# A change to a kernel

A Trainium2 kernel in raw Bass. Each change is traced through the code before it is run; then its result is given, and at the end why.

## The inputs

From the reference program:

~~~python
D_MODEL = 2048
BATCH = 1
SEQ = 256
DEPTH = 1
GRID_W = 64
CTX_LEN = 256
RET_HEADS = 4
RET_DK = 256
RET_DV = 256
GLA_HEADS = 4
GLA_DK = 128
GLA_DV = 256
GLA_LOW_RANK = 16
GLA_GATE_NORM = 16.0
CHUNK = 64
D_FF = ((8 * D_MODEL // 3 + 255) // 256) * 256
ROPE_BASE = 10000.0
EPS = 1e-6
RET_QK = RET_HEADS * RET_DK
RET_VW = RET_HEADS * RET_DV
GLA_KW = GLA_HEADS * GLA_DK
GLA_VW = GLA_HEADS * GLA_DV
SPLIT_SIZES = (RET_QK, RET_VW, GLA_KW, GLA_VW, 2 * GLA_LOW_RANK,
               RET_QK, RET_VW, GLA_KW, GLA_VW, D_MODEL, D_MODEL)
N_CTX_COLS = RET_QK + RET_VW + GLA_KW + GLA_VW + 2 * GLA_LOW_RANK
D_IN = sum(SPLIT_SIZES)
kernel_name = 'hybrid_retention_gla_block'
_drawn_inputs = setup_inputs
def setup_inputs(seed: int = 0) -> dict:
    key = jax.random.key(seed)
    ks = jax.random.split(key, 24)
    f32 = jnp.float32
    def nrm(k, shape, scale):
        return jax.random.normal(k, shape, f32) * scale
    ret_init = np.log(-np.log(1.0 - np.exp(np.linspace(np.log(1.0 / 32), np.log(1.0 / 512), RET_HEADS))))
    ret_decay = jnp.asarray(ret_init, f32)[None, None, :] + nrm(ks[10], (DEPTH, 2, RET_HEADS), 0.05)
    return {
        'x': nrm(ks[0], (BATCH, SEQ, D_MODEL), 1.0),
        'c': nrm(ks[1], (BATCH, D_MODEL), 1.0),
        'ctx': nrm(ks[2], (BATCH, CTX_LEN, D_MODEL), 1.0),
        'c_ctx': nrm(ks[3], (D_MODEL,), 1.0),
        'w_mod': nrm(ks[4], (DEPTH, D_MODEL, 6 * D_MODEL), 0.5 * D_MODEL ** -0.5),
        'b_mod': nrm(ks[5], (DEPTH, 6 * D_MODEL), 0.01),
        'norm_mix_pre': 1.0 + nrm(ks[6], (DEPTH, D_MODEL), 0.05),
        'norm_mix_post': 1.0 + nrm(ks[7], (DEPTH, D_MODEL), 0.05),
        'norm_ffn_pre': 1.0 + nrm(ks[8], (DEPTH, D_MODEL), 0.05),
        'norm_ffn_post': 1.0 + nrm(ks[9], (DEPTH, D_MODEL), 0.05),
        'w_in': nrm(ks[11], (DEPTH, D_MODEL, D_IN), D_MODEL ** -0.5),
        'ret_decay': ret_decay,
        'gla_a_up': nrm(ks[12], (DEPTH, 2, GLA_LOW_RANK, GLA_KW), GLA_LOW_RANK ** -0.5),
        'gla_a_bias': nrm(ks[13], (DEPTH, 2, GLA_KW), 0.01),
        'ret_gn': 1.0 + nrm(ks[14], (DEPTH, RET_VW), 0.05),
        'gla_gn': 1.0 + nrm(ks[15], (DEPTH, GLA_VW), 0.05),
        'w_up_ret': nrm(ks[16], (DEPTH, RET_VW, D_MODEL), RET_VW ** -0.5),
        'w_up_gla': nrm(ks[17], (DEPTH, GLA_VW, D_MODEL), GLA_VW ** -0.5),
        'w_out': nrm(ks[18], (DEPTH, D_MODEL, D_MODEL), D_MODEL ** -0.5),
        'ffn_w_gate': nrm(ks[19], (DEPTH, D_MODEL, D_FF), D_MODEL ** -0.5),
        'ffn_w_up': nrm(ks[20], (DEPTH, D_MODEL, D_FF), D_MODEL ** -0.5),
        'ffn_w_down': nrm(ks[21], (DEPTH, D_FF, D_MODEL), D_FF ** -0.5),
    }
def setup_inputs(seed=0):
    import zlib
    import numpy as np
    out = dict(_drawn_inputs(seed))
    spreads = {}
    factors = {'b_mod': 3.098,
     'norm_mix_post': 3.506,
     'norm_ffn_pre': 2.85,
     'norm_ffn_post': 3.806,
     'gla_a_bias': 8.0,
     'ret_gn': 5.467,
     'gla_gn': 5.275}
    for name, (base, spread) in spreads.items():
        noise = np.random.default_rng([zlib.crc32(name.encode()), seed]).standard_normal(out[name].shape)
        drawn = base * np.exp(spread * noise) if base else spread * noise
        out[name] = __import__('jax').numpy.asarray(drawn.astype(out[name].dtype))
    for name, factor in factors.items():
        out[name] = (out[name] * factor).astype(out[name].dtype)
    return out
~~~

## The kernel

This version passes the check below. Parts that the changes do not touch are left out, as marked.

~~~python
import math
from contextlib import ExitStack
import numpy as np
import concourse.bass as bass
from concourse import mybir
F32 = mybir.dt.float32
F32R = mybir.dt.float32r
U8 = mybir.dt.uint8
ALU = mybir.AluOpType
ACT = mybir.ActivationFunctionType
AX_X = mybir.AxisListType.X
P = 128
D = 2048
KT = D // P
L = 256
MT = L // P
N = 512
RH, RDK = 4, 256
GH, GDK, GDV = 4, 128, 256
LOW = 16
D_FF = ((8 * D // 3 + 255) // 256) * 256
C_RK, C_RV, C_GK, C_GV, C_GA = 0, 1024, 2048, 2560, 3584
C_RQ, C_RG, C_GQ, C_GG, C_GATE_A = 3616, 4640, 5664, 6176, 7200
D_IN = 11296
EPS = 1e-6
GATE_NORM = 16.0
CTX_BLOCKS = C_GA // N
LAT_BLOCKS = (D_IN - C_RQ) // N
FF_BLOCKS = D_FF // N
OUT_BLOCKS = D // N
RAW, SPLIT = 8, 4
MOD_BLOCKS = 8
QUARTERS = 4
LEVELS = [1, 2, 4, 8, 16, 32, 64, 128]
def constants():
    f = np.float32
    n_f = RDK // 4
    inv = (f(10000.0) ** (-np.arange(n_f, dtype=f) / f(n_f))).astype(f)
    t = np.arange(L)
    ang = np.concatenate([(t // 64).astype(f)[:, None] * inv, (t % 64).astype(f)[:, None] * inv], axis=-1)
    rope = np.stack([np.cos(ang), np.sin(ang)], axis=1).astype(f)
    rope = rope.reshape(MT, P, 2, P).transpose(1, 2, 0, 3)
    s = np.arange(L)[:, None]
    before = (s < np.arange(L + 1)[None, :]).astype(f).reshape(MT, P, L + 1).transpose(1, 0, 2)
    after = (s > np.arange(L)[None, :]).astype(f).reshape(MT, P, L).transpose(1, 0, 2)
    i = np.arange(L)[None, :]
    delta = i - s
    dist = np.stack([np.maximum(delta, 0), np.maximum(-delta, 0), i + L - s, L - i + s], axis=0).astype(f)
    dist = dist.reshape(4, MT, P, L).transpose(2, 0, 1, 3)
    a, b = np.arange(P)[:, None], np.arange(P)[None, :]
    mask = np.stack([((a // h != b // h) & (a // (2 * h) == b // (2 * h))) for h in LEVELS[:-1]], axis=1)
    take = np.array([[1, 0], [0, 1], [1, 0], [0, 1]], dtype=f)
    return {"k_ident": np.eye(P, dtype=f), "k_take": take, "k_rope": np.ascontiguousarray(rope),
            "k_before": np.ascontiguousarray(before), "k_after": np.ascontiguousarray(after),
            "k_dist": np.ascontiguousarray(dist),
            "k_mask": np.ascontiguousarray(mask.astype(f))}
def build(nc, x, c, ctx_in, c_ctx, w_mod, b_mod, norm_mix_pre, norm_mix_post, norm_ffn_pre, norm_ffn_post,
# ... lines 58 to 60 left out
    px = nc.dram_tensor("px", (L, D_IN), F32, kind="Internal").ap()
    pc = nc.dram_tensor("pc", (L, C_GA), F32, kind="Internal").ap()
    kwd = nc.dram_tensor("kwd", (2, L, GH * GDK), F32, kind="Internal").ap()
    gwd = nc.dram_tensor("gwd", (2, D), F32, kind="Internal").ap()
    accd = nc.dram_tensor("accd", (3, P, D), F32, kind="Internal").ap()
    hsd = nc.dram_tensor("hsd", (L, D), F32, kind="Internal").ap()
    with ExitStack() as ctx:
        cursor = [(nc.sbuf_base + 31) // 32 * 32]
        def at(name, shape, dt, offset):
            return nc.alloc_sbuf_tensor_at(name, shape, dt, offset=offset)
        def keep(name, shape, dt=F32):
            size = math.prod(shape[1:]) * (4 if dt != mybir.dt.uint8 else 1)
            off = cursor[0]
            cursor[0] += (size + 31) // 32 * 32
            return at(name, shape, dt, off)
        sems = {}
        def S(name):
            if name not in sems:
                sems[name] = ctx.enter_context(nc.semaphore(name))
            return sems[name]
        raw = keep("raw", [P, RAW, 2, N])
        w_hi = keep("w_hi", [P, SPLIT, 2, N], F32R)
        w_lo = keep("w_lo", [P, SPLIT, 2, N], F32R)
# ... lines 84 to 88 left out
        ident = keep("ident", [P, P])
        ones = keep("ones", [P, 1])
        rope = keep("rope", [P, 2, MT, P])
        before = keep("before", [P, MT, L + 1])
        after = keep("after", [P, MT, L])
        rows = keep("rows", [P, P])
        cols = keep("cols", [P, 112])
        cols2 = keep("cols2", [P, 96])
        gw_cols = keep("gw_cols", [P, 2, KT])
        gw_rows = keep("gw_rows", [KT, P])
        csil = keep("csil", [P, 2 * KT])
        c4 = keep("c4", [P, 4, KT], F32R)
        take = keep("take", [4, 2])
        mod_t = keep("mod_t", [P, 32, 2])
        scale1 = keep("scale1", [P, 2, KT])
        mod2 = keep("mod2", [P, 2, KT])
        lg = keep("lg", [P, 2 * RH])
        mask = keep("mask", [P, 7, P], U8)
# ... lines 107 to 115 left out
        K = 1024
        def reg(name, shape, kb, dt=F32):
            return at(name, shape, dt, base + kb * K)
# ... lines 119 to 123 left out
        mask_f = reg("mask_f", [P, 7, P], 88)
        rows2 = reg("rows2", [96, P], 92)
        junk0 = reg("junk0", [P, D], 32)
        mod_row = reg("mod_row", [4, MOD_BLOCKS, N], 64)
        wm = reg("wm", [P, 2, D], 64)
        ga_w = reg("ga_w", [P, KT, 2 * LOW], 80)
        ga_hl = reg("ga_hl", [P, KT, 2, 2 * LOW], 82, F32R)
# ... lines 131 to 181 left out
        ps = ctx.enter_context(nc.psum_tensor("ps", [P, 8, N], F32))
        psf = ps[:, :, :].rearrange("p b n -> p (b n)")
        def bank(b, n=1):
            return psf[:, b * N:(b + n) * N]
        landed = [S(f"raw_landed{j}") for j in range(RAW)]
        w_high, w_low, w_used = S("w_high_ready"), S("w_low_ready"), S("w_slot_used")
# ... lines 188 to 198 left out
        pc_t = pc.rearrange("(m p) n -> p m n", p=P)
        opening = []
        for n in range(MOD_BLOCKS):
            opening += [("mod", n, j) for j in range(8)]
            opening += [("ctx", (n - 3) // 2, e) for e in range(2)] if n in (3, 5, 7) else []
        opening += [("ctx", QUARTERS - 1, e) for e in range(2)]
        mod_end = [opening.index(("mod", n, 7)) for n in range(MOD_BLOCKS)]
        S_CTX = len(opening) - 8
        S_LAT = S_CTX + 8 * CTX_BLOCKS
        S_UP = S_LAT + 8 * LAT_BLOCKS
        S_OUT = S_UP + 8 * OUT_BLOCKS
        S_FFN = S_OUT + 8 * OUT_BLOCKS
        DOWN_SLOTS = D_FF // P // 2
        S_DOWN = S_FFN + 16 * FF_BLOCKS
        def chunk_of(n):
            return n // KT, n % KT
        def late_chunk(p):
            return 8 * (CTX_BLOCKS - 1) + CHUNK_AT.index(p) if p in CHUNK_AT else None
        CHUNK_AT = [0, 2, 4, 6, 9, 11, 13, 15, 17, 19, 22, 24, 26, 28, 30, 31]
        H1_AT = [mod_end[n] + 5 for n in (1, 3, 5)]
        block = ctx.enter_context(nc.Block())
        @block.sync
        def _(sp):
            def slot(s, j, src, k, col):
                if isinstance(s, int):
                    s, j = 0, s + j
                q = j % RAW
                if not isinstance(s, int) or j >= RAW:
                    sp.wait_ge(w_low, s + (j - RAW + 1))
                sp.dma_start(raw[:, q, :, :], src[:, k:k + 2, bass.ds(col, N)]).then_inc(landed[q], 16)
            for r0, v in ((0, c), (16, c_ctx)):
                sp.dma_start(rows[r0:r0 + 16, :], v.rearrange("(r q) -> r q", q=P)).then_inc(S("rows_landed"), 16)
            for place, (kind, n, j) in enumerate(opening):
                if place == RAW:
                    for m in range(4):
                        src = x if m < 2 else ctx_in
                        sp.dma_start(xn[:, m, :], src[(m % 2) * P:(m % 2 + 1) * P, :]).then_inc(S(f"x_landed{m}"), 16)
                if kind == "mod":
                    slot(place, 0, w_mod_k, 2 * j, (n % 2) * D + (n // 2) * N)
                else:
                    slot(place, 0, w_in_k, 4 * n + 2 * j, 0)
            for j in range(8):
                slot(S_CTX + 8, j, w_in_k, 2 * j, N)
            with sp.Fori(0, (CTX_BLOCKS - 3) // 2) as i:
                for u in range(2):
                    for j in range(8):
                        slot(i * 16 + (S_CTX + 16 + 8 * u), j, w_in_k, 2 * j, i * (2 * N) + (2 + u) * N)
            for j in range(8):
                slot(S_CTX + 48, j, w_in_k, 2 * j, 6 * N)
            for t in range(3):
                for j in range(8):
                    slot(S_LAT + 8 * t, j, w_in_k, 2 * j, C_RQ + t * N)
            with sp.Fori(0, 6) as i:
                for u in range(2):
                    for j in range(8):
                        slot(i * 16 + (S_LAT + 8 * (3 + u)), j, w_in_k, 2 * j, i * (2 * N) + (C_RQ + (3 + u) * N))
            with sp.Fori(0, OUT_BLOCKS) as i:
                for j in range(8):
                    slot(i * 8 + S_UP, j, w_ur_k if j < 4 else w_ug_k, 2 * (j % 4), i * N)
            with sp.Fori(0, OUT_BLOCKS) as i:
                for j in range(8):
                    slot(i * 8 + S_OUT, j, w_out_k, 2 * j, i * N)
            with sp.Fori(0, FF_BLOCKS) as i:
                for j in range(16):
                    slot(i * 16 + S_FFN, j, w_fg_k if j < 8 else w_fu_k, 2 * (j % 8), i * N)
            for n in range(OUT_BLOCKS):
                for j in range(DOWN_SLOTS):
                    s = S_DOWN + n * DOWN_SLOTS + j
                    sp.wait_ge(w_low, s - RAW + 1)
                    sp.dma_start(raw[:, s % RAW, :, :], w_fd_k[:, 2 * j:2 * j + 2, n * N:(n + 1) * N])\
                      .then_inc(landed[s % RAW], 16)
            for m in range(MT):
                for n in range(OUT_BLOCKS):
                    sp.wait_ge(S("final_ready"), OUT_BLOCKS * m + n + 1)
                    sp.dma_start(out[m * P:(m + 1) * P, n * N:(n + 1) * N], y2[:, m, n * N:(n + 1) * N])\
                      .then_inc(S("out_stored"), 16)
            sp.wait_ge(S("out_stored"), 16 * MT * OUT_BLOCKS)
        def scale_pair(eng, k0, ready):
            for k in (k0, k0 + 1):
                for e in range(2):
                    t = xr_t[:, k, e * L:(e + 1) * L]
                    last = eng.tensor_scalar(t, t, scale1[:, e, k:k + 1], mod_t[:, k, e:e + 1], ALU.mult, ALU.add)
            last.then_inc(S(ready), 1)
        def low_pair(eng, k, done):
            eng.wait_ge(S("h1_hi"), k // 2 + 1)
            for e, (lo, hi) in enumerate(((h_lo, h_hi), (hc_lo, hc_hi))):
                last = eng.tensor_tensor(lo[:, k:k + 2, :], xr_t[:, k:k + 2, e * L:(e + 1) * L],
                                         hi[:, k:k + 2, :].bitcast(F32), ALU.subtract)
            last.then_inc(S(done), 1)
        @block.gpsimd
        def _(pool):
# ... lines 290 to 308 left out
                    pool.dma_start(a_up[r:r + LOW, d, :], gla_a_up[d]).then_inc(S("a_up_landed"), 16)
            pool.dma_start(a_up[4 * LOW:4 * LOW + 1, :, :], gla_a_bias.rearrange("(a d) n -> a d n", a=1))\
                .then_inc(S("a_up_landed"), 16)
            pool.wait_ge(S("xr_by_dve"), 8)
            pool.wait_ge(S("xr_by_act"), 8)
            for q in range(QUARTERS - 1):
                pool.wait_ge(S("scale1_ready"), 2 * q + 2)
                scale_pair(pool, 4 * q, "h1_by_pool")
                low_pair(pool, 4 * q, "h1_lo")
                low_pair(pool, 4 * q + 2, "h1_lo")
            pool.wait_ge(S("mod_cols_done"), MOD_BLOCKS)
            pool.dma_start(ga_w[:, :, :], w_in_k[:, :, C_GA:C_GA + 2 * LOW]).then_inc(S("ga_landed"), 16)
            pool.dma_start(rope[:, :, :, :], k_rope).then_inc(S("tables_landed"), 16)
# ... lines 322 to 351 left out
            def add_ctx_decay(h):
                pool.wait_ge(S("dctx_exp"), h + 1)
                pool.tensor_tensor(dmat[:, h, 0:2, :], dmat[:, h, 0:2, :], d_ctx[:, h, :, :], ALU.add)\
                    .then_inc(S("dctx_ready"), 1)
            def load(dst, src, col, name):
                pool.dma_start(dst, src[:, :, bass.ds(col, dst.shape[2])]).then_inc(S(name), 16)
            def load_g_qk(h):
                load(g_q[:, :, :], px_t, h * GDK + C_GQ, "g_qk_landed")
                load(g_k[:, :, :], px_t, h * GDK + C_GK, "g_qk_landed")
            def load_g_kw(h):
                for d in range(2):
                    load(g_kw[:, d, :, :], kwd[d].rearrange("(m p) n -> p m n", p=P), h * GDK, "g_v_landed")
            def load_r_kc(h):
                load(r_kc[:, :, :], pc_t, h * RDK + C_RK, "r_kc_landed")
            def load_r_qk(h):
                load(r_q[:, :, :], px_t, h * RDK + C_RQ, "r_qk_landed")
                load(r_k[:, :, :], px_t, h * RDK + C_RK, "r_qk_landed")
            def load_v(h):
                load(g_v[:, 0:2, :], pc_t, h * GDV + C_GV, "g_v_landed")
                load(g_v[:, 2:4, :], px_t, h * GDV + C_GV, "g_v_landed")
                load(r_v[:, 0:2, :], pc_t, h * RDK + C_RV, "r_v_landed")
                load(r_v[:, 2:4, :], px_t, h * RDK + C_RV, "r_v_landed")
            def load_r_gate(h):
                load(r_g[:, :, :], px_t, h * RDK + C_RG, "gates_landed")
            def load_g_gate(h):
                load(g_g[:, :, :], px_t, h * GDV + C_GG, "gates_landed")
# ... lines 378 to 473 left out
        def _(act):
            def split(s, j):
                if isinstance(s, int):
                    s, j = 0, s + j
                    act.wait_ge(landed[j % RAW], 16 * (j // RAW + 1))
                else:
                    act.wait_ge(landed[j % RAW], s * 2 + 16 * (j // RAW + 1))
                if not isinstance(s, int) or j >= SPLIT:
                    act.wait_ge(w_used, s + (j - SPLIT + 1))
                act.activation(w_hi[:, j % SPLIT, :, :], raw[:, j % RAW, :, :], ACT.Copy).then_inc(w_high, 1)
            def stage_ctx(b, group):
                act.wait_ge(w_used, b * 8 + (S_CTX + 8))
                for m in range(4):
                    if not isinstance(b, int) or b > 0:
                        act.wait_ge(stored[m], b * 16)
                    act.activation(stage[:, m, :], bank(4 * group + m), ACT.Copy).then_inc(staged[m], 1)
            def store_ctx(b):
                for m in range(4):
                    act.wait_ge(staged[m], b + 1)
                    act.dma_start((px if m < 2 else pc)[m % 2 * P:(m % 2 + 1) * P, bass.ds(b * N, N)], stage[:, m, :])\
                        .then_inc(stored[m], 16)
# ... lines 495 to 506 left out
            def load_chunk(i, n, g, k):
                if not isinstance(i, int) or n >= 2:
                    act.wait_ge(S("wm_used"), i * 16 + (n - 1))
                act.dma_start(wm[:, n % 2, :], w_mod_k[:, k, bass.ds(i * D + (2 + g) * D, D)])\
                    .then_inc(S(f"wm_landed{n % 2}"), 16)
            act.dma_start(ident[:, :], k_ident).then_inc(S("rows_landed"), 16)
            r0 = 32
            for v, n in ((norm_mix_pre, 16), (norm_ffn_pre, 16), (ret_gn, 8), (gla_gn, 8), (b_mod[0:2 * D], 32)):
                act.dma_start(rows[r0:r0 + n, :], v.rearrange("(r q) -> r q", q=P)).then_inc(S("rows_landed"), 16)
                r0 += n
            act.wait_ge(S("cols_turned"), 1)
            act.activation(csil[:, :], bank(7)[:, 0:2 * KT], ACT.Silu).then_inc(S("cols_ready"), 1)
            act.wait_ge(S("cols_ready"), 1)
            act.activation(c4[:, 0:2, :], csil[:, :].rearrange("p (s k) -> p s k", s=2), ACT.Copy).then_inc(S("cols_ready"), 1)
            act.activation(cols[:, :], bank(7)[:, 0:112], ACT.Copy).then_inc(S("cols_ready"), 1)
            def square_x(m):
                act.wait_ge(S(f"x_landed{m}"), 16)
                if m > 0:
                    act.wait_ge(S("square"), m)
                act.activation(junk0[:, :], xn[:, m, :], ACT.Square, accum_out=ssq[:, m:m + 1]).then_inc(S("square"), 1)
            def take_x(m):
                for g in (1, 3):
                    act.wait_ge(S("x_turned"), 4 * m + g + 1)
                    act.activation(xr_t[:, 4 * g:4 * g + 4, m * P:(m + 1) * P],
                                   bank(g).rearrange("p (k n) -> p k n", k=4), ACT.Copy).then_inc(S("xr_by_act"), 1)
            def take_mod_row(n):
                act.wait_ge(w_used, mod_end[n] + 1)
                act.activation(mod_row[:, n, :], bank(4 + n % 2)[0:4, :], ACT.Copy).then_inc(S("mod_row_ready"), 1)
            def high_pair(k):
                q = k // 4
                if k % 4 == 0 and q < QUARTERS - 1:
                    act.wait_ge(S("h1_by_pool"), q + 1)
                else:
                    act.wait_ge(S("h1_by_dve"), q + 1 + (k == KT - 2))
                act.activation(h_hi[:, k:k + 2, :], xr_t[:, k:k + 2, 0:L], ACT.Copy)
                act.activation(hc_hi[:, k:k + 2, :], xr_t[:, k:k + 2, L:2 * L], ACT.Copy).then_inc(S("h1_hi"), 1)
            for s in range(len(opening)):
                if s == 6:
                    act.wait_ge(S("cols_turned"), 2)
                    act.activation(cols2[:, :], bank(6)[:, 0:96], ACT.Copy).then_inc(S("cols_ready"), 1)
                if s == RAW:
                    for m in range(4):
                        square_x(m)
                        if m > 0:
                            take_x(m - 1)
                if s == RAW + 1:
                    take_x(3)
                if s == 16:
                    act.wait_ge(S("consts_landed"), 16 * 2)
                    act.activation(lg[:, :], lg[:, :], ACT.Exp).then_inc(S("lg_exp"), 1)
                if s - 5 in mod_end:
                    take_mod_row(mod_end.index(s - 5))
                if s - 5 in H1_AT:
                    high_pair(4 * H1_AT.index(s - 5))
                if s - 6 in H1_AT:
                    high_pair(4 * H1_AT.index(s - 6) + 2)
                split(s, 0)
            take_mod_row(MOD_BLOCKS - 1)
            high_pair(KT - 4)
            high_pair(KT - 2)
            act.wait_ge(S("mod_cols_done"), MOD_BLOCKS)
            load_chunk(0, 0, 0, 0)
            for j in range(8):
# ... lines 570 to 694 left out
            def turn_merged(n):
                act.wait_ge(S("turned"), n + 1)
                act.activation(h_hi[:, bass.ds(n * 4, 4), :], bank(4, 2).rearrange("p (q n) -> p q n", q=4), ACT.Copy)\
                    .then_inc(S("turned_hi"), 1)
# ... lines 699 to 736 left out
            def turn_hidden(n):
                act.wait_ge(S("turned"), n + (OUT_BLOCKS + 1))
                act.activation(hid_hi[:, bass.ds(n * 4, 4), :], bank(4, 2).rearrange("p (q n) -> p q n", q=4), ACT.Copy)\
                    .then_inc(S("turned_hi"), 1)
# ... lines 741 to 779 left out
        def _(dve):
            def split(s, j):
                if isinstance(s, int):
                    s, j = 0, s + j
                dve.wait_ge(w_high, s + (j + 1))
                dve.tensor_tensor(w_lo[:, j % SPLIT, :, :], raw[:, j % RAW, :, :],
                                  w_hi[:, j % SPLIT, :, :].bitcast(F32), ALU.subtract).then_inc(w_low, 1)
            def add_chunk(i, n, g, k):
                b = n % 2
                a = acc[:, bass.ds(i + g, 1), :].rearrange("p o n -> p (o n)")
                dve.wait_ge(S(f"wm_landed{b}"), i * 128 + 16 * (n // 2 + 1))
                if k == 0:
                    dve.tensor_scalar(a, wm[:, b, :], csil[:, k:k + 1], None, ALU.mult).then_inc(S("wm_used"), 1)
                else:
                    dve.wait_ge(S("wm_used"), i * 16 + n)
                    dve.scalar_tensor_tensor(out=a, in0=wm[:, b, :], scalar=csil[:, k:k + 1], in1=a,
                                             op0=ALU.mult, op1=ALU.add).then_inc(S("wm_used"), 1)
            dve.memset(hr[:, 0, 0:1, :], 0.0).then_inc(S("ret_head_done"), 1)
            dve.memset(hr[:, 1, 0:1, :], 0.0).then_inc(S("gla_head_done"), 1)
            dve.wait_ge(S("cols_ready"), 2)
            dve.tensor_tensor(c4[:, 2:4, :], csil[:, :].rearrange("p (s k) -> p s k", s=2), c4[:, 0:2, :].bitcast(F32),
                              ALU.subtract).then_inc(S("c4_ready"), 1)
            def scale_x(m):
                dve.wait_ge(S("square"), m + 1)
                dve.tensor_scalar(ssq[:, m:m + 1], ssq[:, m:m + 1], 1.0 / D, EPS, ALU.mult, ALU.add)\
                    .then_inc(S("ssq_ready"), 1)
                dve.wait_ge(S("rstd_ready"), m + 1)
                dve.tensor_scalar(xn[:, m, :], xn[:, m, :], rstd[:, m:m + 1], None, ALU.mult).then_inc(S("x_scaled"), 1)
            def take_x(m):
                for g in (0, 2):
                    dve.wait_ge(S("x_turned"), 4 * m + g + 1)
                    dve.tensor_copy(xr_t[:, 4 * g:4 * g + 4, m * P:(m + 1) * P],
                                    bank(g).rearrange("p (k n) -> p k n", k=4)).then_inc(S("xr_by_dve"), 1)
            def modulate(q):
                dve.wait_ge(S("cols_ready"), 3)
                dve.wait_ge(S("mod_cols_done"), 2 * q + 2)
                for a in range(2):
                    k = slice(a * KT + 4 * q, a * KT + 4 * q + 4)
                    dve.tensor_tensor(mod_t[:, k, :], bank(6)[:, 0:64].rearrange("p (k s) -> p k s", s=2)[:, k, :],
                                      cols[:, 80:112].rearrange("p (k o) -> p k o", o=1)[:, k, :].broadcast_to([P, 4, 2]),
                                      ALU.add).then_inc(S("mod_ready"), 1)
                dve.wait_ge(S("mod_ready"), 2 * q + 2)
                for e in range(2):
                    dve.scalar_tensor_tensor(out=scale1[:, e, 4 * q:4 * q + 4], in0=mod_t[:, KT + 4 * q:KT + 4 * q + 4, e],
                                             scalar=1.0, in1=cols[:, 2 * KT + 4 * q:2 * KT + 4 * q + 4],
                                             op0=ALU.add, op1=ALU.mult).then_inc(S("scale1_ready"), 1)
                dve.wait_ge(S("scale1_ready"), 2 * q + 2)
            for s in range(len(opening)):
                if s == RAW:
                    for m in range(4):
                        scale_x(m)
                        if m > 0:
                            take_x(m - 1)
                if s == RAW + 1:
                    take_x(3)
                if s == 16:
                    dve.wait_ge(S("consts_landed"), 16 * 2)
                    dve.tensor_copy(mask[:, :, :], mask_f[:, :, :]).then_inc(S("mask_ready"), 1)
                if s in H1_AT:
                    q = H1_AT.index(s)
                    modulate(q)
                    if q == 0:
                        dve.wait_ge(S("xr_by_act"), 8)
                    scale_pair(dve, 4 * q + 2, "h1_by_dve")
                split(s, 0)
            modulate(QUARTERS - 1)
            scale_pair(dve, KT - 4, "h1_by_dve")
            scale_pair(dve, KT - 2, "h1_by_dve")
            dve.wait_ge(S("h1_lo"), KT // 2 - 2)
            low_pair(dve, KT - 4, "h1_lo")
            low_pair(dve, KT - 2, "h1_lo")
            for j in range(8):
                split(S_CTX + 8, j)
                if j == 0:
                    dve.wait_ge(S("h1_lo"), KT // 2)
                add_chunk(0, j, 0, j)
            with dve.Fori(0, 2) as i:
                for u in range(2):
# ... lines 858 to 891 left out
                def view(d, a):
                    return cum[:, d, bass.ds(i, 1), a:a + L].rearrange("p o (b u e) -> p (o b) u e", u=2, e=h)
                def mid(d):
                    return view(d, 0)[:, :, 1, 0:1].broadcast_to([P, n, h])
# ... lines 896 to 903 left out
            def state_exponents(i):
                dve.tensor_tensor(g_st[:, 1:2, :], cum[:, 1, bass.ds(i, 1), L:L + 1].broadcast_to([P, 1, L]),
                                  cum[:, 1, bass.ds(i, 1), 0:L], ALU.subtract).then_inc(S("g_st_arg"), 1)
# ... lines 907 to 919 left out
            def hold(n):
                dve.memset(spare[:, n:n + 1], 0.0)
# ... lines 922 to 1075 left out
            def mean_squares(r):
                dve.wait_ge(S("y_square"), 2 * OUT_BLOCKS * r)
                dve.tensor_reduce(ssq[:, 0:MT], ssy[:, :, :], AX_X, ALU.add).then_inc(S("ssy_ready"), 1)
                dve.wait_ge(S("ssy_ready"), 2 * r - 1)
                dve.tensor_scalar(ssq[:, 0:MT], ssq[:, 0:MT], 1.0 / D, EPS, ALU.mult, ALU.add).then_inc(S("ssy_ready"), 1)
# ... lines 1081 to 1136 left out
                                             op0=ALU.mult, op1=ALU.add).then_inc(S("final_ready"), 1)
        @block.tensor
        def _(pe):
            def products(s, j, k, last_k, tiles, first_bank, between=None):
                if isinstance(s, int):
                    s, j = 0, s + j
                q = j % SPLIT
                pe.wait_ge(w_high, s + (j + 1))
                for e in range(2):
                    for n, (hi, lo, m) in enumerate(tiles):
                        o = bank(first_bank + n)
                        kk, c = k + e, slice(m * P, (m + 1) * P)
                        pe.matmul(o, hi[:, kk, c], w_hi[:, q, e, :], start=kk == 0, stop=False)
                    for n, (hi, lo, m) in enumerate(tiles):
                        o = bank(first_bank + n)
                        kk, c = k + e, slice(m * P, (m + 1) * P)
                        pe.matmul(o, lo[:, kk, c], w_hi[:, q, e, :], start=False, stop=False)
                if between is not None:
                    between()
                pe.wait_ge(w_low, s + (j + 1))
                for e in range(2):
                    for n, (hi, lo, m) in enumerate(tiles):
                        o = bank(first_bank + n)
                        kk, c = k + e, slice(m * P, (m + 1) * P)
                        last = pe.matmul(o, hi[:, kk, c], w_lo[:, q, e, :], start=False, stop=kk == last_k)
                last.then_inc(w_used, 1)
            LAT = [(h_hi, h_lo, 0), (h_hi, h_lo, 1)]
            CTX = LAT + [(hc_hi, hc_lo, 0), (hc_hi, hc_lo, 1)]
            pe.wait_ge(S("rows_landed"), 16 * 8)
            pe.transpose(bank(7)[:, 0:112], rows[0:112, :], ident[0:112, 0:112]).then_inc(S("cols_turned"), 1)
            pe.wait_ge(S("c4_ready"), 1)
            def take_mod_columns(n):
                pe.wait_ge(S("mod_row_ready"), n + 1)
                if n == 0:
                    pe.wait_ge(S("cols_ready"), 4)
                if n % 2 == 0 and n > 0:
                    pe.wait_ge(S("mod_ready"), n)
                for r in range(4):
                    k = (n % 2) * KT + (n // 2) * 4 + r
                    last = pe.matmul(bank(6)[:, 2 * k:2 * k + 2], mod_row[:, n, r * P:(r + 1) * P], take[:, :],
                                     start=True, stop=True)
                last.then_inc(S("mod_cols_done"), 1)
            def turn_x(m):
                pe.wait_ge(S("x_scaled"), m + 1)
                for g in range(4):
                    if m > 0:
                        pe.wait_ge(S("xr_by_act" if g % 2 else "xr_by_dve"), 2 * (m - 1) + g // 2 + 1)
                    for r in range(4):
                        last = pe.transpose(bank(g)[:, r * P:(r + 1) * P], xn[:, m, (4 * g + r) * P:(4 * g + r + 1) * P],
                                            ident[:, :])
                    last.then_inc(S("x_turned"), 1)
            for s, (kind, n, j) in enumerate(opening):
                if s == RAW:
                    for m in range(4):
                        turn_x(m)
                if kind == "mod":
                    if n >= 2 and j == 0:
                        pe.wait_ge(S("mod_row_ready"), n - 1)
                    pe.wait_ge(w_low, s + 1)
                    for e in range(2):
                        k = 2 * j + e
                        for w in (w_hi, w_lo):
                            last = pe.matmul(bank(4 + n % 2)[0:4, :], c4[:, :, k], w[:, s % SPLIT, e, :],
                                             start=k == 0 and w is w_hi, stop=k == KT - 1 and w is w_lo)
                    last.then_inc(w_used, 1)
                else:
                    pe.wait_ge(S("h1_lo"), 2 * n + j + 1)
                    if n == 0 and j == 0:
                        pe.wait_ge(S("xr_by_act"), 8)
                        pe.wait_ge(S("xr_by_dve"), 8)
                    take_n = 2 * n + 3 if n < QUARTERS - 1 and j == 0 else None
                    products(s, 0, 4 * n + 2 * j, KT - 1, CTX, 0,
                             between=(lambda t=take_n: take_mod_columns(t)) if take_n is not None else None)
                if s == 3:
                    pe.wait_ge(S("rows2_landed"), 16 * 4)
                    pe.transpose(bank(6)[:, 0:96], rows2[:, :], ident[0:96, 0:96]).then_inc(S("cols_turned"), 1)
                if s - 2 in mod_end and mod_end.index(s - 2) in (0, 1, 2, 4, 6):
                    take_mod_columns(mod_end.index(s - 2))
            def ctx_block(s, b, group):
                if not isinstance(b, int) or b >= 2:
                    pe.wait_ge(staged[3], b - 1)
                for j in range(8):
                    products(s, j, 2 * j, KT - 1, CTX, 4 * group)
            pe.wait_ge(S("mod_ready"), 2 * QUARTERS)
            ctx_block(S_CTX + 8, 1, 1)
            with pe.Fori(0, 2) as i:
# ... lines 1223 to 1268 left out
            def add_partitions(sums, g, dst, first):
                for k in range(KT):
                    last = pe.matmul(dst[:, first + k:first + k + 1], sums[:, g, k * P:(k + 1) * P], ones[:, :],
                                     start=True, stop=True)
                last.then_inc(S("partitions_added"), 1)
            def turn_gate_weight(d, dst):
                pe.wait_ge(S("mod2_part"), 2 + 4 * d)
                pe.transpose(dst[0:KT, 0:P], gw_cols[:, d, :], ident[:, :]).then_inc(S("gw_turned"), 1)
            def wait_pair(i, t):
                if isinstance(i, int) and i == 0 and t < 2:
                    pe.wait_ge(staged[3], CTX_BLOCKS)
                else:
                    pe.wait_ge(staged[2 * (t % 2) + 1], i + (CTX_BLOCKS + t // 2))
            def lat_block(s, i, t, at):
                wait_pair(i, t)
                for j in range(8):
                    products(s, j, 2 * j, KT - 1, LAT, 2 * (t % 2))
                    at(j)
# ... lines 1287 to 1471 left out
            for n in range(OUT_BLOCKS):
# ... lines 1473 to 1478 left out
                HID = [(hid_hi, hid_lo, 0), (hid_hi, hid_lo, 1)]
# ... lines 1480 to 1485 left out
STACKED = ["w_mod", "b_mod", "norm_mix_pre", "norm_mix_post", "norm_ffn_pre", "norm_ffn_post", "w_in", "ret_decay",
        "gla_a_up", "gla_a_bias", "ret_gn", "gla_gn", "w_up_ret", "w_up_gla", "w_out", "ffn_w_gate", "ffn_w_up",
        "ffn_w_down"]
def kernel(**inputs):
# ... lines 1490 to 1497 left out
    args = {n: nc.dram_tensor(f"in_{n}", a.shape, mybir.dt.from_np(a.dtype), kind="ExternalInput").ap()
            for n, a in arrays.items()}
    out = nc.dram_tensor("result", (L, D), F32, kind="ExternalOutput").ap()
# ... lines 1501 to 1504 left out
~~~

## The check

Each version is built for the chip and then run in the instruction-level simulator with its race detector on. The run must end, and the outputs must be finite and agree with the reference within bounds. A version can fail by a data race, a semaphore race, a deadlock, NaN or inf, wrong values, a read of memory that it has not written, or a refusal by the build. The simulator fills memory that was never written with NaN and refuses most reads of bytes that still belong to an earlier tile. The race detector takes semaphore waits and drains, with what follows from them, as order. Queue order serves between TensorE's matmuls and transposes, except in the row-tile case below; on another engine it does not order a compute instruction's write after an earlier compute instruction's read, whatever the distance. It also counts as data races, when nothing orders them, two engines on one PSUM bank and 32-partition quadrant, reads included; two matmuls from different row tiles of one tiling mode into one bank and quadrant; and two Pool instructions in which different Q7 cores both read or both write the same 16 partitions, the cores being counted from each operand's start partition. A wait on an engine's compute instruction covers its earlier compute instructions. Most reads of SBUF or PSUM bytes last written under another tensor's name are refused, padding included.

## Change 1, to the kernel above

~~~diff
--- before.py
+++ after.py
@@ -30,6 +30,7 @@
 OUT_BLOCKS = D // N
 RAW, SPLIT = 8, 4
 MOD_BLOCKS = 8
+GROUP = 32
 QUARTERS = 4
 LEVELS = [1, 2, 4, 8, 16, 32, 64, 128]
 def constants():
@@ -49,7 +50,7 @@
     dist = dist.reshape(4, MT, P, L).transpose(2, 0, 1, 3)
     a, b = np.arange(P)[:, None], np.arange(P)[None, :]
     mask = np.stack([((a // h != b // h) & (a // (2 * h) == b // (2 * h))) for h in LEVELS[:-1]], axis=1)
-    take = np.array([[1, 0], [0, 1], [1, 0], [0, 1]], dtype=f)
+    take = (np.arange(3 * GROUP)[:, None] % GROUP == np.arange(2)[None, :]).astype(f)
     return {"k_ident": np.eye(P, dtype=f), "k_take": take, "k_rope": np.ascontiguousarray(rope),
             "k_before": np.ascontiguousarray(before), "k_after": np.ascontiguousarray(after),
             "k_dist": np.ascontiguousarray(dist),
@@ -97,8 +98,7 @@
         gw_cols = keep("gw_cols", [P, 2, KT])
         gw_rows = keep("gw_rows", [KT, P])
         csil = keep("csil", [P, 2 * KT])
-        c4 = keep("c4", [P, 4, KT], F32R)
-        take = keep("take", [4, 2])
+        take = keep("take", [3 * GROUP, 2])
         mod_t = keep("mod_t", [P, 32, 2])
         scale1 = keep("scale1", [P, 2, KT])
         mod2 = keep("mod2", [P, 2, KT])
@@ -124,7 +124,8 @@
         mask_f = reg("mask_f", [P, 7, P], 88)
         rows2 = reg("rows2", [96, P], 92)
         junk0 = reg("junk0", [P, D], 32)
-        mod_row = reg("mod_row", [4, MOD_BLOCKS, N], 64)
+        mod_row = reg("mod_row", [3 * GROUP, MOD_BLOCKS, N], 64)
+        c_pad = reg("c_pad", [P, KT, GROUP], 82)
         wm = reg("wm", [P, 2, D], 64)
         ga_w = reg("ga_w", [P, KT, 2 * LOW], 80)
         ga_hl = reg("ga_hl", [P, KT, 2, 2 * LOW], 82, F32R)
@@ -199,10 +200,12 @@
         pc_t = pc.rearrange("(m p) n -> p m n", p=P)
         opening = []
         for n in range(MOD_BLOCKS):
-            opening += [("mod", n, j) for j in range(8)]
-            opening += [("ctx", (n - 3) // 2, e) for e in range(2)] if n in (3, 5, 7) else []
+            opening += [("mod", n, j) for j in range(4)]
+            opening += [("ctx", 2, e) for e in range(2)] if n == MOD_BLOCKS - 1 else []
+            opening += [("mod", n, j) for j in range(4, 8)]
+            opening += [("ctx", (n - 2) // 2, n % 2)] if 2 <= n < 6 else []
         opening += [("ctx", QUARTERS - 1, e) for e in range(2)]
-        mod_end = [opening.index(("mod", n, 7)) for n in range(MOD_BLOCKS)]
+        place_of = {slot: place for place, slot in enumerate(opening)}
         S_CTX = len(opening) - 8
         S_LAT = S_CTX + 8 * CTX_BLOCKS
         S_UP = S_LAT + 8 * LAT_BLOCKS
@@ -215,7 +218,6 @@
         def late_chunk(p):
             return 8 * (CTX_BLOCKS - 1) + CHUNK_AT.index(p) if p in CHUNK_AT else None
         CHUNK_AT = [0, 2, 4, 6, 9, 11, 13, 15, 17, 19, 22, 24, 26, 28, 30, 31]
-        H1_AT = [mod_end[n] + 5 for n in (1, 3, 5)]
         block = ctx.enter_context(nc.Block())
         @block.sync
         def _(sp):
@@ -223,7 +225,13 @@
                 if isinstance(s, int):
                     s, j = 0, s + j
                 q = j % RAW
-                if not isinstance(s, int) or j >= RAW:
+                if isinstance(s, int) and RAW <= j < len(opening) + RAW:
+                    kind, n, m = opening[j - RAW]
+                    if kind == "mod":
+                        sp.wait_ge(S("mod_used"), 8 * n + m + 1)
+                    else:
+                        sp.wait_ge(w_low, 2 * n + m + 1)
+                elif not isinstance(s, int) or j >= RAW:
                     sp.wait_ge(w_low, s + (j - RAW + 1))
                 sp.dma_start(raw[:, q, :, :], src[:, k:k + 2, bass.ds(col, N)]).then_inc(landed[q], 16)
             for r0, v in ((0, c), (16, c_ctx)):
@@ -309,13 +317,6 @@
                     pool.dma_start(a_up[r:r + LOW, d, :], gla_a_up[d]).then_inc(S("a_up_landed"), 16)
             pool.dma_start(a_up[4 * LOW:4 * LOW + 1, :, :], gla_a_bias.rearrange("(a d) n -> a d n", a=1))\
                 .then_inc(S("a_up_landed"), 16)
-            pool.wait_ge(S("xr_by_dve"), 8)
-            pool.wait_ge(S("xr_by_act"), 8)
-            for q in range(QUARTERS - 1):
-                pool.wait_ge(S("scale1_ready"), 2 * q + 2)
-                scale_pair(pool, 4 * q, "h1_by_pool")
-                low_pair(pool, 4 * q, "h1_lo")
-                low_pair(pool, 4 * q + 2, "h1_lo")
             pool.wait_ge(S("mod_cols_done"), MOD_BLOCKS)
             pool.dma_start(ga_w[:, :, :], w_in_k[:, :, C_GA:C_GA + 2 * LOW]).then_inc(S("ga_landed"), 16)
             pool.dma_start(rope[:, :, :, :], k_rope).then_inc(S("tables_landed"), 16)
@@ -478,7 +479,9 @@
                     act.wait_ge(landed[j % RAW], 16 * (j // RAW + 1))
                 else:
                     act.wait_ge(landed[j % RAW], s * 2 + 16 * (j // RAW + 1))
-                if not isinstance(s, int) or j >= SPLIT:
+                if isinstance(s, int) and j < len(opening) + SPLIT - 1:
+                    act.wait_ge(w_used, j - len(opening) + SPLIT + 1)
+                else:
                     act.wait_ge(w_used, s + (j - SPLIT + 1))
                 act.activation(w_hi[:, j % SPLIT, :, :], raw[:, j % RAW, :, :], ACT.Copy).then_inc(w_high, 1)
             def stage_ctx(b, group):
@@ -517,7 +520,8 @@
             act.wait_ge(S("cols_turned"), 1)
             act.activation(csil[:, :], bank(7)[:, 0:2 * KT], ACT.Silu).then_inc(S("cols_ready"), 1)
             act.wait_ge(S("cols_ready"), 1)
-            act.activation(c4[:, 0:2, :], csil[:, :].rearrange("p (s k) -> p s k", s=2), ACT.Copy).then_inc(S("cols_ready"), 1)
+            act.wait_ge(S("c_pad_zero"), 1)
+            act.activation(c_pad[:, :, 0:2], csil[:, :].rearrange("p (s k) -> p k s", s=2), ACT.Copy).then_inc(S("cols_ready"), 1)
             act.activation(cols[:, :], bank(7)[:, 0:112], ACT.Copy).then_inc(S("cols_ready"), 1)
             def square_x(m):
                 act.wait_ge(S(f"x_landed{m}"), 16)
@@ -530,40 +534,40 @@
                     act.activation(xr_t[:, 4 * g:4 * g + 4, m * P:(m + 1) * P],
                                    bank(g).rearrange("p (k n) -> p k n", k=4), ACT.Copy).then_inc(S("xr_by_act"), 1)
             def take_mod_row(n):
-                act.wait_ge(w_used, mod_end[n] + 1)
-                act.activation(mod_row[:, n, :], bank(4 + n % 2)[0:4, :], ACT.Copy).then_inc(S("mod_row_ready"), 1)
+                act.wait_ge(S("mod_used"), 8 * (n + 1))
+                act.activation(mod_row[:, n, :], bank(4 + n % 2)[0:3 * GROUP, :], ACT.Copy).then_inc(S("mod_row_ready"), 1)
             def high_pair(k):
-                q = k // 4
-                if k % 4 == 0 and q < QUARTERS - 1:
-                    act.wait_ge(S("h1_by_pool"), q + 1)
-                else:
-                    act.wait_ge(S("h1_by_dve"), q + 1 + (k == KT - 2))
+                act.wait_ge(S("h1_ready"), k // 2 + 1)
                 act.activation(h_hi[:, k:k + 2, :], xr_t[:, k:k + 2, 0:L], ACT.Copy)
                 act.activation(hc_hi[:, k:k + 2, :], xr_t[:, k:k + 2, L:2 * L], ACT.Copy).then_inc(S("h1_hi"), 1)
-            for s in range(len(opening)):
-                if s == 6:
-                    act.wait_ge(S("cols_turned"), 2)
-                    act.activation(cols2[:, :], bank(6)[:, 0:96], ACT.Copy).then_inc(S("cols_ready"), 1)
-                if s == RAW:
-                    for m in range(4):
-                        square_x(m)
-                        if m > 0:
-                            take_x(m - 1)
-                if s == RAW + 1:
-                    take_x(3)
-                if s == 16:
-                    act.wait_ge(S("consts_landed"), 16 * 2)
-                    act.activation(lg[:, :], lg[:, :], ACT.Exp).then_inc(S("lg_exp"), 1)
-                if s - 5 in mod_end:
-                    take_mod_row(mod_end.index(s - 5))
-                if s - 5 in H1_AT:
-                    high_pair(4 * H1_AT.index(s - 5))
-                if s - 6 in H1_AT:
-                    high_pair(4 * H1_AT.index(s - 6) + 2)
-                split(s, 0)
-            take_mod_row(MOD_BLOCKS - 1)
-            high_pair(KT - 4)
-            high_pair(KT - 2)
+            def split_ctx(n, m):
+                place, i = place_of["ctx", n, m], 2 * n + m
+                act.wait_ge(landed[place % RAW], 16 * (place // RAW + 1))
+                if i >= SPLIT:
+                    act.wait_ge(w_used, i - SPLIT + 1)
+                act.activation(w_hi[:, i % SPLIT, :, :], raw[:, place % RAW, :, :], ACT.Copy)\
+                    .then_inc(w_high, 1 if i < 7 else 1 + 8 * MOD_BLOCKS)
+            act.wait_ge(S("cols_turned"), 2)
+            act.activation(cols2[:, :], bank(6)[:, 0:96], ACT.Copy).then_inc(S("cols_ready"), 1)
+            for m in range(4):
+                square_x(m)
+                if m > 0:
+                    take_x(m - 1)
+            take_x(3)
+            act.wait_ge(S("consts_landed"), 16 * 2)
+            act.activation(lg[:, :], lg[:, :], ACT.Exp).then_inc(S("lg_exp"), 1)
+            for n in range(MOD_BLOCKS):
+                take_mod_row(n)
+                if n % 2 == 1:
+                    high_pair(2 * n - 2)
+                    high_pair(2 * n)
+                if 2 <= n < 6:
+                    split_ctx((n - 2) // 2, n % 2)
+                if n == 6:
+                    split_ctx(2, 0)
+                    split_ctx(2, 1)
+            split_ctx(3, 0)
+            split_ctx(3, 1)
             act.wait_ge(S("mod_cols_done"), MOD_BLOCKS)
             load_chunk(0, 0, 0, 0)
             for j in range(8):
@@ -794,11 +798,9 @@
                     dve.wait_ge(S("wm_used"), i * 16 + n)
                     dve.scalar_tensor_tensor(out=a, in0=wm[:, b, :], scalar=csil[:, k:k + 1], in1=a,
                                              op0=ALU.mult, op1=ALU.add).then_inc(S("wm_used"), 1)
+            dve.memset(c_pad[:, :, :], 0.0).then_inc(S("c_pad_zero"), 1)
             dve.memset(hr[:, 0, 0:1, :], 0.0).then_inc(S("ret_head_done"), 1)
             dve.memset(hr[:, 1, 0:1, :], 0.0).then_inc(S("gla_head_done"), 1)
-            dve.wait_ge(S("cols_ready"), 2)
-            dve.tensor_tensor(c4[:, 2:4, :], csil[:, :].rearrange("p (s k) -> p s k", s=2), c4[:, 0:2, :].bitcast(F32),
-                              ALU.subtract).then_inc(S("c4_ready"), 1)
             def scale_x(m):
                 dve.wait_ge(S("square"), m + 1)
                 dve.tensor_scalar(ssq[:, m:m + 1], ssq[:, m:m + 1], 1.0 / D, EPS, ALU.mult, ALU.add)\
@@ -824,34 +826,36 @@
                                              scalar=1.0, in1=cols[:, 2 * KT + 4 * q:2 * KT + 4 * q + 4],
                                              op0=ALU.add, op1=ALU.mult).then_inc(S("scale1_ready"), 1)
                 dve.wait_ge(S("scale1_ready"), 2 * q + 2)
-            for s in range(len(opening)):
-                if s == RAW:
-                    for m in range(4):
-                        scale_x(m)
-                        if m > 0:
-                            take_x(m - 1)
-                if s == RAW + 1:
-                    take_x(3)
-                if s == 16:
-                    dve.wait_ge(S("consts_landed"), 16 * 2)
-                    dve.tensor_copy(mask[:, :, :], mask_f[:, :, :]).then_inc(S("mask_ready"), 1)
-                if s in H1_AT:
-                    q = H1_AT.index(s)
-                    modulate(q)
-                    if q == 0:
-                        dve.wait_ge(S("xr_by_act"), 8)
-                    scale_pair(dve, 4 * q + 2, "h1_by_dve")
-                split(s, 0)
-            modulate(QUARTERS - 1)
-            scale_pair(dve, KT - 4, "h1_by_dve")
-            scale_pair(dve, KT - 2, "h1_by_dve")
-            dve.wait_ge(S("h1_lo"), KT // 2 - 2)
-            low_pair(dve, KT - 4, "h1_lo")
-            low_pair(dve, KT - 2, "h1_lo")
+            def split_ctx(n, m):
+                place, i = place_of["ctx", n, m], 2 * n + m
+                dve.wait_ge(w_high, i + 1)
+                dve.tensor_tensor(w_lo[:, i % SPLIT, :, :], raw[:, place % RAW, :, :],
+                                  w_hi[:, i % SPLIT, :, :].bitcast(F32), ALU.subtract)\
+                    .then_inc(w_low, 1 if i < 7 else 1 + 8 * MOD_BLOCKS)
+            for m in range(4):
+                scale_x(m)
+                if m > 0:
+                    take_x(m - 1)
+            take_x(3)
+            dve.wait_ge(S("consts_landed"), 16 * 2)
+            dve.tensor_copy(mask[:, :, :], mask_f[:, :, :]).then_inc(S("mask_ready"), 1)
+            dve.wait_ge(S("xr_by_act"), 8)
+            for n in range(MOD_BLOCKS):
+                if n % 2 == 1:
+                    modulate(n // 2)
+                    scale_pair(dve, 2 * n - 2, "h1_ready")
+                    scale_pair(dve, 2 * n, "h1_ready")
+                    low_pair(dve, 2 * n - 2, "h1_lo")
+                    low_pair(dve, 2 * n, "h1_lo")
+                if 2 <= n < 6:
+                    split_ctx((n - 2) // 2, n % 2)
+                if n == 6:
+                    split_ctx(2, 0)
+                    split_ctx(2, 1)
+            split_ctx(3, 0)
+            split_ctx(3, 1)
             for j in range(8):
                 split(S_CTX + 8, j)
-                if j == 0:
-                    dve.wait_ge(S("h1_lo"), KT // 2)
                 add_chunk(0, j, 0, j)
             with dve.Fori(0, 2) as i:
                 for u in range(2):
@@ -1137,7 +1141,7 @@
                                              op0=ALU.mult, op1=ALU.add).then_inc(S("final_ready"), 1)
         @block.tensor
         def _(pe):
-            def products(s, j, k, last_k, tiles, first_bank, between=None):
+            def products(s, j, k, last_k, tiles, first_bank, between=None, used=1):
                 if isinstance(s, int):
                     s, j = 0, s + j
                 q = j % SPLIT
@@ -1159,12 +1163,12 @@
                         o = bank(first_bank + n)
                         kk, c = k + e, slice(m * P, (m + 1) * P)
                         last = pe.matmul(o, hi[:, kk, c], w_lo[:, q, e, :], start=False, stop=kk == last_k)
-                last.then_inc(w_used, 1)
+                last.then_inc(w_used, used)
             LAT = [(h_hi, h_lo, 0), (h_hi, h_lo, 1)]
             CTX = LAT + [(hc_hi, hc_lo, 0), (hc_hi, hc_lo, 1)]
             pe.wait_ge(S("rows_landed"), 16 * 8)
             pe.transpose(bank(7)[:, 0:112], rows[0:112, :], ident[0:112, 0:112]).then_inc(S("cols_turned"), 1)
-            pe.wait_ge(S("c4_ready"), 1)
+            pe.wait_ge(S("cols_ready"), 2)
             def take_mod_columns(n):
                 pe.wait_ge(S("mod_row_ready"), n + 1)
                 if n == 0:
@@ -1185,33 +1189,41 @@
                         last = pe.transpose(bank(g)[:, r * P:(r + 1) * P], xn[:, m, (4 * g + r) * P:(4 * g + r + 1) * P],
                                             ident[:, :])
                     last.then_inc(S("x_turned"), 1)
-            for s, (kind, n, j) in enumerate(opening):
-                if s == RAW:
+            def mod_slot(n, j):
+                place = place_of["mod", n, j]
+                pe.wait_ge(landed[place % RAW], 16 * (place // RAW + 1))
+                for e in range(2):
+                    k = 2 * j + e
+                    g = k % 3
+                    last = pe.matmul(bank(4 + n % 2)[g * GROUP:(g + 1) * GROUP, :], c_pad[:, k, :],
+                                     raw[:, place % RAW, e, :], start=k < 3, stop=k >= KT - 3,
+                                     tile_position=(0, g * GROUP))
+                last.then_inc(S("mod_used"), 1)
+            def ctx_slot(n, m, between=None):
+                pe.wait_ge(S("h1_lo"), 2 * n + m + 1)
+                i = 2 * n + m
+                products(i, 0, 2 * i, KT - 1, CTX, 0, between, 1 if i < 7 else 1 + 8 * MOD_BLOCKS)
+            for n in range(MOD_BLOCKS):
+                if n >= 2:
+                    pe.wait_ge(S("mod_row_ready"), n - 1)
+                for j in range(8):
+                    mod_slot(n, j)
+                    if n == 0 and j == 3:
+                        pe.wait_ge(S("rows2_landed"), 16 * 4)
+                        pe.transpose(bank(6)[:, 0:96], rows2[:, :], ident[0:96, 0:96]).then_inc(S("cols_turned"), 1)
+                    if n > 0 and j == 1 and n != 6 and n != 4:
+                        take_mod_columns(n - 1)
+                if n == 0:
                     for m in range(4):
                         turn_x(m)
-                if kind == "mod":
-                    if n >= 2 and j == 0:
-                        pe.wait_ge(S("mod_row_ready"), n - 1)
-                    pe.wait_ge(w_low, s + 1)
-                    for e in range(2):
-                        k = 2 * j + e
-                        for w in (w_hi, w_lo):
-                            last = pe.matmul(bank(4 + n % 2)[0:4, :], c4[:, :, k], w[:, s % SPLIT, e, :],
-                                             start=k == 0 and w is w_hi, stop=k == KT - 1 and w is w_lo)
-                    last.then_inc(w_used, 1)
-                else:
-                    pe.wait_ge(S("h1_lo"), 2 * n + j + 1)
-                    if n == 0 and j == 0:
-                        pe.wait_ge(S("xr_by_act"), 8)
-                        pe.wait_ge(S("xr_by_dve"), 8)
-                    take_n = 2 * n + 3 if n < QUARTERS - 1 and j == 0 else None
-                    products(s, 0, 4 * n + 2 * j, KT - 1, CTX, 0,
-                             between=(lambda t=take_n: take_mod_columns(t)) if take_n is not None else None)
-                if s == 3:
-                    pe.wait_ge(S("rows2_landed"), 16 * 4)
-                    pe.transpose(bank(6)[:, 0:96], rows2[:, :], ident[0:96, 0:96]).then_inc(S("cols_turned"), 1)
-                if s - 2 in mod_end and mod_end.index(s - 2) in (0, 1, 2, 4, 6):
-                    take_mod_columns(mod_end.index(s - 2))
+                    pe.wait_ge(S("xr_by_act"), 8)
+                    pe.wait_ge(S("xr_by_dve"), 8)
+                if 2 <= n < 6:
+                    ctx_slot((n - 2) // 2, n % 2, (lambda t=n: take_mod_columns(t)) if n % 2 else None)
+            ctx_slot(2, 0, lambda: take_mod_columns(MOD_BLOCKS - 1))
+            ctx_slot(2, 1)
+            ctx_slot(3, 0)
+            ctx_slot(3, 1)
             def ctx_block(s, b, group):
                 if not isinstance(b, int) or b >= 2:
                     pe.wait_ge(staged[3], b - 1)
~~~

### Trace

1. Inventory of the diff, in order.
 - `GROUP = 32`; `take` becomes a 96x2 table; `c4` goes; `mod_row` grows to 96 partitions at 64 KiB; new `c_pad` [P,16,32] at 82 KiB.
 - `opening` is reordered; `place_of` replaces `mod_end` and `H1_AT`.
 - Sync `slot`: ring waits on `mod_used` or `w_low`.
 - Pool: its scale and low pairs go.
 - ACT: new `split` threshold; `c_pad` fill behind `c_pad_zero`; `take_mod_row` on `mod_used`; `high_pair` on `h1_ready`; `split_ctx`; a per-n loop.
 - DVE: memset of `c_pad`, `split_ctx`, a per-n loop; the `h1_lo` wait before `add_chunk` goes.
 - PE: `used` argument, `mod_slot` on column tiles of banks 4 and 5, `ctx_slot`, and relocated `take_mod_columns` calls (bank 6).

2. Places. Blocks 0 and 1 are 0..15; mod 2 is 16..23 and ctx(0,0) 24; mod 3 is 25..32 and ctx(0,1) 33; mod 4 34..41, ctx(1,0) 42; mod 5 43..50, ctx(1,1) 51; mod 6 52..59; mod 7 60..63, ctx(2,0) and (2,1) 64, 65, mod 7 again 66..69; ctx(3,x) 70, 71. The length is 72 and `S_CTX` is 64, which suits the count after the opening.

3. Raw ring. Place 8 waits `mod_used` >= 1, the matmul that read place 0. Place 32 reuses place 24, ctx(0,0), and waits `w_low` >= 1; DVE gave that after `w_high`, so the ACT read is covered too. Place 79 reuses place 71 and waits `w_low` >= 8; the last ctx split adds 65, giving 7 + 65 = 72. Place 80 waits 73, the split of 72. The ring holds.

4. w ring at the seam. `split(72)` waits `w_used` >= 5, and its slot 0 was last read by ctx item 4. 73 and 74 wait 6 and 7. 75 waits 72 = 7 + 65. Item 7 sits in slot 3 = 75 % 4. The counts agree. Is an increment of 65 on a compute instruction legal? The Trainium skill's overview says compute semaphores increment by 1, without saying that a builder rejects more; this stays a small build risk.

5. Modulation arithmetic. k goes to quadrant k % 3; `start=k < 3` opens quadrants 0, 1, 2 once each, and k = 13, 14, 15 close 1, 2, 0. The PSUM page of the Trainium skill gives a zero region of bank x written quadrants, so the three starts do not disturb each other. Output start partitions 0, 32, 64 match `tile_position=(0, g * GROUP)`, and all share row tile 0. Rows 32g+s hold partial sums of input s; `take` adds them over the three groups. Columns 2..31 of `c_pad` are zero by the memset, so all 96 rows are written before ACT copies them.

6. `c_pad` order: DVE memset, `c_pad_zero` >= 1, ACT write, `cols_ready` 2, PE. `ga_hl` shares 82 KiB, but `ga_w` is loaded only after `mod_cols_done` 8, which follows every mod matmul on PE. Other regions at 82 KiB are in left-out lines.

7. Bank reuse. Block n >= 2 waits `mod_row_ready` >= n-1, so ACT has left bank 4 + n%2. Bank 6: `take_mod_columns(0)` waits `cols_ready` 4; 2, 4 and 6 wait `mod_ready` 2, 4, 6. The calls go 0 (n=1), 1 (n=2), 2 (n=3, j=1), 3 (inside ctx(0,1)), 4 (n=5, j=1), 5 (inside ctx(1,1)), 6 (n=7), 7 (inside ctx(2,0)). Each occurs once.

8. x phase. ACT runs square 0, 1, take 0, square 2, take 1, square 3, take 2, take 3, and DVE matches. PE `turn_x(1)` needs `xr_by_act` and `xr_by_dve` from m=0, which both reach. Before ctx writes banks 0..3, PE waits both at 8. No cycle here.

9. First trips of the per-n loops.
 - n=0: ACT `take_mod_row(0)` waits `mod_used` 8, reached.
 - n=1: ACT `take_mod_row(1)` at 16, then `high_pair(0)` waits `h1_ready` 1. DVE `modulate(0)` waits `mod_cols_done` 2, which PE gives at n=2, j=1 with no `w_high` in front. It passes.
 - n=2: ACT takes row 2 at `mod_used` 24 and runs `split_ctx(0, 0)`, so `w_high` = 1. DVE makes `w_low` 1. PE finishes ctx(0,0).

10. Trip n=3, where a ctx slot carries the column take. Can PE reach `take_mod_columns(3)`?
 - PE: mod 3 with take 2 at j=1 gives `mod_cols_done` = 3. Then `ctx_slot(0, 1, lambda take 3)`; `h1_lo` >= 2 is met; `products(1, 0, ...)` executes `pe.wait_ge(w_high, s + (j + 1))` = 2 before `between()`.
 - ACT: `take_mod_row(3)` at `mod_used` 32 passes. Next is `high_pair(4)`, `act.wait_ge(S("h1_ready"), k // 2 + 1)` = 3. Only after `high_pair(6)` comes `split_ctx(0, 1)`, the sole source of `w_high` = 2.
 - DVE: `modulate(1)` waits `mod_cols_done` >= 2*1+2 = 4 before `scale_pair(dve, 4, "h1_ready")`, the source of `h1_ready` = 3.
 - The fourth `mod_cols_done` is take 3, behind the PE wait.

 The circle is PE on `w_high` 2, ACT on `h1_ready` 3, DVE on `mod_cols_done` 4, PE.

11. Could another increment break it? `w_high` rises only in ACT `split` and `split_ctx`; `h1_ready` only in the DVE scale pairs, as Pool's were removed; `mod_cols_done` only in `take_mod_columns`, and the n=4, j=1 call is excluded and lies later on PE anyway. Nothing frees it. The old order let ACT split ctx items before the high pairs of the next quarter.

12. The removed `h1_lo` wait before `add_chunk`. The address of `acc` is left out. At j=0 DVE has waited `wm_landed0`, behind `mod_cols_done` 8 and so `h1_lo` >= 6; reads of `xr_t` for k >= 12 are not covered by that. Whether `acc` group 0 touches them is not visible, and the point lies after n=3.

13. Weighing. The cycle at n=3 is met on every schedule, before the seam and before `add_chunk`. Builder objections to `tile_position` or to the increment of 65 are possible but unsupported. The forecast is a hang in the opening, with PE, ACT and DVE each waiting on the next.

Verdict before the run: it deadlocks (chance of passing: 3 in 100).

### Result

The version deadlocked.

~~~text
DeadlockException: Deadlock detected!
simulate(): machine quiescent with 64 timeline(s) still parked — deadlock:
  core 0 I-1103: parked on SemWait { wait: SyncWait { sync_type: semaphore, id: 135, ant_name: Some("mod_cols_done"), wait_mode: sem_ge_imm, wait_value: Some(8), wait_reg: None }, receive_overhead_ns: 8 }
  core 0 I-1425: parked on SemWait { wait: SyncWait { sync_type: semaphore, id: 194, ant_name: Some("h1_ready"), wait_mode: sem_ge_imm, wait_value: Some(3), wait_reg: None }, receive_overhead_ns: 8 }
  core 0 I-227: parked on SemWait { wait: SyncWait { sync_type: semaphore, id: 109, ant_name: Some("w_low_ready"), wait_mode: sem_ge_imm, wait_value: Some(2), wait_reg: None }, receive_overhead_ns: 0 }
[cut]
~~~

## Trying a fix

Step 10 found this: I-1425 on `h1_ready` 3 is ACT in `high_pair(4)`, I-227 on `w_low_ready` 2 is sync or PE, I-1103 on `mod_cols_done` 8 likely Pool; the rest is cut. ACT must run `split_ctx(0, 1)` before `high_pair(4)`.

~~~diff
--- before.py
+++ after.py
@@ -559,9 +559,9 @@
             for n in range(MOD_BLOCKS):
                 take_mod_row(n)
+                if 2 <= n < 6:
+                    split_ctx((n - 2) // 2, n % 2)
                 if n % 2 == 1:
                     high_pair(2 * n - 2)
                     high_pair(2 * n)
-                if 2 <= n < 6:
-                    split_ctx((n - 2) // 2, n % 2)
                 if n == 6:
                     split_ctx(2, 0)
~~~

`w_high` reaches 2 at n=3 and 4 at n=5 before ACT waits for `h1_ready`, so takes 3 and 5 run and DVE's `modulate` proceeds. Items 1 and 3 use fresh slots and need no `w_used`. Item 4 is split at n=6, so take 7 is free too. The main risk is a hidden race at `add_chunk`: its wait on `h1_lo` 8 was removed and the place of `acc` is not printed. Left-out uses of `c_pad`'s bytes weigh less. Chance of passing: 66 in 100.

The patched version passed the check.

The run confirms the cure: the circle opens, and the wait on `h1_lo` that the forecast feared, a guess about left-out lines, shows no fault. No chip ran it. I-227 on `w_low_ready` 2 is sync at place 41, since PE stands before its own wait on `w_low` 2, at `w_high` 2. "ACT must run" is too strong: `take_mod_columns(3)` and, at n=5, `take_mod_columns(5)` called before `products` would also serve. ACT's high pairs now wait for the raw slot.

## Why change 1 failed

The deciding rule comes from the code: each engine meets its waits in program order, so a callback between two waits of `products` cannot supply what the first of them needs. Before the change, ACT split both ctx items, at places 32 and 33, long before `high_pair(4)` at s = 41. A chip would hang as well: each semaphore in the circle is raised by one engine only, and that engine's next increment stands behind its own wait.

The trace in hindsight. The forecast was right. Step 10 decided it, and step 11 shut out other incrementers. The ring and seam counts in steps 2 to 4 recount correctly. The failing run built, so the doubts over `tile_position` and the increment of 65 as build refusals are settled. Step 12 rested on the left-out address of `acc`; the patched version leaves the `h1_lo` wait removed and passed, so the check raises nothing there, which says nothing about the chip.

To carry over. When work is hung inside a product as a callback between its high and low waits, list what must be true before the callback runs, and check that no engine supplying the first wait must first wait, directly or through other engines, for something the callback itself produces.
